# A change to a kernel

A Trainium2 kernel in raw Bass. Each change is traced through the code before it is run; then its result is given, and at the end why.

## The inputs

From the reference program:

~~~python
D_MODEL = 1024
BATCH = 1
SEQ = 256
DEPTH = 1
MEM_LEN = 256
N_MIXERS = 4
GROUP_WIDTH = D_MODEL // N_MIXERS
N_HEADS = 4
HEAD_DIM = GROUP_WIDTH // N_HEADS
GLA_KEY_DIM = HEAD_DIM // 2
GLA_LOWRANK = 16
GLA_GATE_NORM = 16.0
GDN_CONV = 4
CHUNK = 64
ROPE_BASE = 10000.0
XATTN_HEADS = 4
XATTN_HEAD_DIM = D_MODEL // XATTN_HEADS
D_FF = 2816
FFN_CONV = 3
EPS = 1e-6
IN_SPLITS = (
    GROUP_WIDTH, GROUP_WIDTH, GROUP_WIDTH, GROUP_WIDTH,
    GROUP_WIDTH, GROUP_WIDTH, GROUP_WIDTH, N_HEADS, N_HEADS, GROUP_WIDTH,
    N_HEADS * GLA_KEY_DIM, N_HEADS * GLA_KEY_DIM, GROUP_WIDTH, GLA_LOWRANK, GROUP_WIDTH,
    GROUP_WIDTH, GROUP_WIDTH, GROUP_WIDTH, GROUP_WIDTH,
)
IN_WIDTH = sum(IN_SPLITS)
DEPTH_2 = 2
GRID_W = 64
CTX_LEN = 256
D_FF_2 = 2752
N_MOD = 9
D_FOURIER = D_MODEL // 2
FOURIER_CH = 128
FOURIER_GROUPS = D_FOURIER // FOURIER_CH
D_SGU = D_MODEL // 2
SGU_CH = 128
SGU_GROUPS = D_SGU // SGU_CH
CHUNK_2 = 128
HEAD_DIM_2 = 128
N_KV_HEADS = 2
def setup_inputs(seed=0):
    out = dict(first_inputs(seed))
    for name, value in second_inputs(seed + 1).items():
        if name != "x":
            out[name + "_2"] = value
    return out
def setup_inputs(seed=0):
    import zlib
    import numpy as np
    out = dict(_drawn_inputs(seed))
    spreads = {}
    factors = {'gdn_norm_w': 8.0,
     'gla_gk_bias': 8.0,
     'gla_norm_w': 8.0,
     'hgrn_norm_w': 8.0,
     'xattn_norm_w': 8.0,
     'mem_norm_w': 8.0,
     'ffn_norm_w': 3.953,
     'final_norm_w': 2.733,
     'ctx_2': 3.536,
     'g_ffn1_2': 5.278,
     'g_mix_2': 4.672,
     'g_ffn2_2': 5.176,
     'g_v_2': 8.0,
     'b_s_2': 8.0,
     'g_q_2': 8.0,
     'g_k_2': 8.0}
    for name, (base, spread) in spreads.items():
        noise = np.random.default_rng([zlib.crc32(name.encode()), seed]).standard_normal(out[name].shape)
        drawn = base * np.exp(spread * noise) if base else spread * noise
        out[name] = __import__('jax').numpy.asarray(drawn.astype(out[name].dtype))
    for name, factor in factors.items():
        out[name] = (out[name] * factor).astype(out[name].dtype)
    return out
~~~

## The kernel

This version passes the check below. Parts that the changes do not touch are left out, as marked.

~~~python
from contextlib import ExitStack
import numpy as np
import concourse.bass as bass
from concourse import mybir
F32 = mybir.dt.float32
F32R = mybir.dt.float32r
I32 = mybir.dt.int32
ACT = mybir.ActivationFunctionType
ALU = mybir.AluOpType
AX_X = mybir.AxisListType.X
P = 128
T = 256
D = 1024
KT = D // P
SLOTS = 3
CHUNK = 2048
EPS = 1e-6
# ... lines 18 to 30 left out
MODS_BEHIND = {
    "w_in_g": {3: (12, 2)},
    "wk": {3: (1, 1)},
    "wq": {3: (3, 2)},
# ... lines 35 to 48 stand in the diff
    return MODS_BEHIND.get(name, {}).get(c, (0, 1))[0]
class Job:
    def __init__(self, name, base, n, size, dram, packed_last=None):
        self.name, self.base, self.n, self.size, self.dram, self.packed_last = name, base, n, size, dram, packed_last
# ... lines 53 to 60 left out
class Step:
    def __init__(self, job, c):
        self.job, self.c = job, c
        self.g = job.base + c
        self.slot = self.g % SLOTS
        self.bank = 2 * self.slot
def steps(job):
    return [Step(job, c) for c in range(job.n)]
def build(nc, io, plan):
    jobs = {}
    sizes, sources = [], []
    for name, n, size, dram in plan:
        job = jobs[name] = Job(name, len(sizes), n, size, dram, io.get(f"{name}_last"))
# ... lines 74 to 79 left out
    for g in range(total):
        loads.append(("main", g))
        count = mods_after.get(g, 0)
# ... lines 83 to 86 left out
    with ExitStack() as ctx:
        def sb(name, shape, dt=F32, scope=ctx):
            return scope.enter_context(nc.sbuf_tensor(name, shape, dt))
        def sem(name):
            return ctx.enter_context(nc.semaphore(name))
        psum = ctx.enter_context(nc.psum_tensor("psum", [P, 8, 512], F32))
        raw = sb("raw", [P, SLOTS, CHUNK])
        w_hi = sb("w_hi", [P, SLOTS, CHUNK], F32R)
        w_lo = sb("w_lo", [P, SLOTS, CHUNK], F32R)
        xc = sb("xc", [P, KT, 2 * T])
        xn_hi = sb("xn_hi", [P, KT, 2 * T], F32R)
        xn_lo = sb("xn_lo", [P, KT, 2 * T], F32R)
        small = sb("small", [P, io["small"].shape[1]])
        ident = sb("ident", [P, P])
        ones = sb("ones", [P, P])
        rot = sb("rot", [P, P])
        row_sums = sb("row_sums", [P, 32])
        work = sb("work", [P, 8192])
        nrm = work[:, 0:KT * 2 * T].rearrange("p (k t) -> p k t", k=KT)
        rstd = sb("rstd", [P, 2 * T])
        mean = sb("mean", [P, 2 * T])
        mods = sb("mods", [P, 144, 2])
        gains = sb("gains", [P, 6, KT])
        scales = sb("scales", [P, 6, KT, 2])
# ... lines 111 to 114 left out
        X = slice(0, T)
        C = slice(T, 2 * T)
        XC = slice(0, 2 * T)
        cols = io["cols"]
        def col(name, k=0):
            return small[:, cols[name] + k:cols[name] + k + 1]
# ... lines 121 to 125 left out
        chunk_done = sem("chunk_done")
        evacuated = sem("evacuated")
        mod_act, mod_used, mod_rows, mod_turned, mod_taken, mod_scaled = (sem(x) for x in (
            "mod_inputs", "mod_chunk_used", "mod_rows_out", "mod_turned", "mod_columns_taken", "mod_scales"))
        def landed(load):
            at = place[load]
# ... lines 132 to 145 left out
        def split_hi(act, g):
            if g >= total:
                return
            slot, size = g % SLOTS, sizes[g]
# ... lines 150 to 153 left out
        def split_lo(dve, g):
            if g >= total:
                return
            slot, size = g % SLOTS, sizes[g]
            dve.wait_ge(hi_ready, g + 1)
            dve.tensor_tensor(w_lo[:, slot, 0:size], raw[:, raw_slot(("main", g)), 0:size], w_hi[:, slot, 0:size].bitcast(F32),
                              ALU.subtract).then_inc(lo_ready, 1)
# ... lines 161 to 163 left out
        def bank_free(pe, s):
            if s.g >= SLOTS:
                pe.wait_ge(evacuated, s.g + 1 - SLOTS)
        def three_passes(pe, out, lhs, rhs, first, last, group=False):
            (lh, ll), (rh, rl) = lhs, rhs
# ... lines 169 to 188 stand in the diff
                    after_chunk(s.c)
        def pe_token_major(pe, job, span, after_tile=None):
            for s in steps(job):
                bank_free(pe, s)
                pe.wait_ge(lo_ready, s.g + 1)
                for tt in range((span.stop - span.start) // P):
# ... lines 195 to 204 left out
        n_sq, n_added, n_sum, n_mean, n_guess, n_rstd, n_scaled, n_hi, n_lo = [sem(x) for x in (
            "norm_squares", "norm_squares_added", "norm_sums", "norm_mean", "norm_guess", "norm_rstd", "norm_scaled", "norm_hi", "norm_lo")]
        class Norm:
            made, scaled, split, squared, added = 0, 0, 0, 0, 0
            def __init__(self, span, scale, shift=None, out=None, tiles=1, direct=None, pool_low=False):
                self.pool_low = pool_low
                self.direct = direct or tiles
                self.tiles = tiles
                self.squared_base = Norm.squared
                Norm.squared += KT // tiles
                self.added_base = Norm.added
                Norm.added += KT - self.direct - 1
                self.j, self.span, self.scale, self.shift, self.out = Norm.made, span, scale, shift, out
                self.w = span.stop - span.start
                self.halves = self.w // T
                self.scaled_base, self.split_base = Norm.scaled, Norm.split
                Norm.made += 1
                Norm.scaled += KT * self.halves
                Norm.split += 0 if out is not None else KT * self.halves
# ... lines 224 to 226 left out
            def act_squares_after(self, act):
                def evac(s):
                    k = s.c * self.tiles
                    tile = slice(k, k + self.tiles)
                    act.wait_ge(evacuated, s.g + 1)
                    act.activation(nrm[:, tile, 0:self.w], xc[:, tile, self.span], ACT.Square).then_inc(n_sq, 1)
                return evac
# ... lines 234 to 239 left out
            def pe(self, pe):
                pe.wait_ge(n_added, self.added_base + KT - self.direct - 1)
                pe.matmul(psum[:, 6, 0:self.w], ones[:, :], nrm[:, 0, 0:self.w], start=True, stop=False)
                for k in range(KT - self.direct, KT):
                    pe.wait_ge(n_sq, self.squared_base + k // self.tiles + 1)
                    mm = pe.matmul(psum[:, 6, 0:self.w], ones[:, :], nrm[:, k, 0:self.w], start=False, stop=(k == KT - 1))
                mm.then_inc(n_sum, 1)
            def act_rest(self, act):
                self.act_guess(act)
                if self.out is None:
                    self.act_high(act, range(KT))
# ... lines 251 to 263 left out
            def dve(self, dve):
                self.dve_stats(dve)
                self.dve_scaled(dve, range(KT))
            def dve_stats(self, dve):
                m, r, j3 = mean[:, 0:self.w], rstd[:, 0:self.w], 3 * self.j
                tmp = work[:, 7168:7168 + self.w]
# ... lines 270 to 306 left out
            def ready(self, pe, k):
                pe.wait_ge(n_lo, self.split_base + (k + 1) * self.halves)
            def ready_at_first(self, pe):
                def before_k(s, k):
                    if s.c == 0:
                        self.ready(pe, k)
                return before_k
# ... lines 314 to 331 left out
            def __init__(self, eng, name):
                self.eng, self.name, self.n = eng, name, 0
# ... lines 334 to 344 left out
        def area(at, n, w=P):
# ... lines 346 to 373 left out
            o(dve.tensor_scalar(ang, ang, col("freq"), None, ALU.mult))
# ... lines 375 to 460 left out
        def newton(dve, o, y, v, tmp, result=None):
# ... lines 462 to 899 left out
        OSQ = [area(at, 2, T) for at in (768, 1792, 3072, 4608)]
        OSUM = [area(at, 2, T) for at in (1280, 0, 3584, 5120)]
        OTMP = [area(at, 2, T) for at in (2304, 2304, 4096, 5632)]
# ... lines 903 to 952 left out
        class Attention:
            units, heads_before = 0, 0
            def __init__(self, heads, parts, keys, q, k, v, scales=None, ready=None):
                self.heads, self.parts, self.keys, self.q, self.k, self.v = heads, parts, keys, q, k, v
                self.scale, self.scales, self.ready = (parts * P) ** -0.5, scales, ready
                self.u0, self.h0 = Attention.units, Attention.heads_before
                Attention.units += 2 * heads
                Attention.heads_before += heads
# ... lines 961 to 995 left out
            def act(self, act):
# ... lines 997 to 1007 left out
                for u in range(2 * self.heads):
# ... lines 1009 to 1011 left out
                    scale = self.scale if self.scales is None else self.scales[:, u:u + 1]
                    act.activation(PROB[u % 2][:, 0:self.keys], psum[:, SCORES[u % 3], 0:self.keys], ACT.Exp, scale=scale,
                                   bias=at_col[:, u % 2:u % 2 + 1], accum_out=at_col[:, 2 + u % 2:3 + u % 2]).then_inc(at_exp, 1)
# ... lines 1015 to 1020 left out
            def dve(self, dve):
# ... lines 1022 to 1027 left out
                def row_max(u):
                    dve.wait_ge(at_scores, self.u0 + u + 1)
                    top, bias = at_col[:, 4 + u % 2:5 + u % 2], at_col[:, u % 2:u % 2 + 1]
# ... lines 1031 to 1050 left out
        def win_pe(pe, job, c, before_k=None, midway=None):
# ... lines 1052 to 1054 left out
            n_tiles = 1 if job == "w_in_small" else 2
# ... lines 1056 to 1065 left out
        def win_evac(act, job, c):
            s = Step(jobs[job], c)
            act.wait_ge(chunk_done, s.g + 1)
            if job == "w_in_small":
                act.activation(zs[:, :], psum[:, s.slot, 0:T], ACT.Copy).then_inc(evacuated, 1)
            else:
                tile = WIN_TILES[job][c]
                act.activation(z[:, tile:tile + 2, :], one_bank(s.slot, T), ACT.Copy).then_inc(evacuated, 1)
        def run_act(act, job, evac, splits=True, counts=False):
            for s in steps(job):
                if splits:
                    split_hi(act, s.g + 2)
                if counts:
# ... lines 1079 to 1087 stand in the diff
                    dve.wait_ge(evacuated, job.base)
                    evac(s)
                if splits and last:
                    split_lo(dve, s.g + 2)
        def pairs_of(s, dst, w=2):
            return dst[:, s.c * w:s.c * w + w, :]
        def act_copy_to(act, dst, func=ACT.Copy, w=T):
            def evac(s):
                act.wait_ge(chunk_done, s.g + 1)
                act.activation(pairs_of(s, dst), psum[:, s.bank:s.bank + 2, 0:w], func).then_inc(evacuated, 1)
            return evac
        def act_tokens_to(act, dst, func=ACT.Copy):
            tiles = dst.shape[1]
            def evac(s):
                act.wait_ge(chunk_done, s.g + 1)
                at = s.c * 256
                out = dst[:, :, at:at + 256]
                got = psum[:, s.bank:s.bank + 2, :].rearrange("p b (n f) -> p (b n) f", f=256)[:, 0:tiles, :]
                act.activation(out, got, func).then_inc(evacuated, 1)
            return evac
        def dve_add_gated(dve, tiles, gate, halves):
            def evac(s):
                dve.wait_ge(chunk_done, s.g + 1)
                for n in range(tiles):
                    k = s.c * tiles + n
                    tile = slice(k, k + 1)
                    for h in range(halves):
                        t = slice(h * T, (h + 1) * T)
                        x, got = xc[:, tile, t], psum[:, s.bank + n:s.bank + n + 1, t]
                        if gate is None:
                            mm = dve.tensor_tensor(x, x, got, ALU.add)
                        else:
                            mm = dve.scalar_tensor_tensor(x, got, gate[:, tile, h], x, ALU.mult, ALU.add)
                mm.then_inc(evacuated, 1)
            return evac
# ... lines 1123 to 1127 left out
        h_lo = sb("h_lo", [P, HALF, 2 * T], F32R, scope=later)
        fbuf = [work[:, 4096 + i * 1024:4096 + (i + 1) * 1024].rearrange("p (n t) -> p n t", n=2) for i in range(SLOTS)]
        def packed(s):
            return s.job.packed_last is not None and s.c == s.job.n - 1
        class Feed:
            chunks = 0
            def __init__(self, name, norm, w, gate, conv=None):
# ... lines 1135 to 1151 stand in the diff
                        if s.c == 0 and k in (0, HALF - 1):
                            pe.wait_ge(ff_lo, base + (HALF - 1 if k == 0 else HALF))
# ... lines 1154 to 1160 stand in the diff
                    def evac(s):
                        b = fbuf[s.slot]
                        n = s.c + base
                        r = slice(0, HD if packed(s) else P)
                        act.wait_ge(chunk_done, s.g + 1)
                        if n >= 2:
                            act.wait_ge(ff_lo, n - 1)
                        if self.conv is None:
                            act.activation(b[r, 0, 0:self.w], psum[r, s.bank, 0:self.w], ACT.Silu).then_inc(ff_gate, 1)
                        else:
                            k = s.c + half * HALF
                            for i in range(2):
                                tap = col("ff_conv2", k + i * FF_TILES)
                                act.activation(b[:, i, 0:T], psum[:, s.bank + i, 0:T], ACT.Copy, scale=tap).then_inc(ff_tap, 1)
# ... lines 1175 to 1177 left out
                        act.wait_ge(evacuated, s.g + 1)
                        out = h_hi[r, s.c:s.c + 1, 0:self.w]
                        act.activation(out, b[r, 1:2, 0:self.w], ACT.Copy).then_inc(ff_hi, 1)
                        if not half and s.c == 6 and within_up is not None:
                            within_up()
                    run_act(act, job, evac, splits=self.conv is None)
# ... lines 1184 to 1190 stand in the diff
                    base, job = self.bases[half], jobs[f"{self.name}_up{half}"]
                    def evac(s):
                        b = fbuf[s.slot]
                        n = s.c + base
                        if self.conv is not None:
# ... lines 1196 to 1205 left out
                            up = b[:, 1, 0:T]
                        else:
                            up = psum[:, s.bank + 1, 0:self.w]
# ... lines 1209 to 1212 left out
                        if packed(s):
                            up = psum[:, s.bank, 0:self.w]
                        dve.tensor_tensor(b[r, 1, 0:self.w], b[r, 0, 0:self.w], up[up_r], ALU.mult).then_inc(evacuated, 1)
# ... lines 1216 to 1218 left out
                    if half and late is not None:
                        late()
                    add = dve_add_gated(dve, 1, self.gate, self.w // T)
                    def add_and(s):
                        add(s)
                        if not half and beside_down is not None:
# ... lines 1225 to 1231 stand in the diff
                    for s in steps(job):
                        if not half and s.c == 8 and within_up is not None:
                            within_up()
                        n = s.c + base
                        b = fbuf[s.slot]
# ... lines 1237 to 1240 left out
                        pool.tensor_tensor(lo, b[r, 1:2, 0:self.w], hi.bitcast(F32), ALU.subtract).then_inc(ff_lo, 1)
# ... lines 1242 to 1246 left out
        def mods_pe(pe, n):
            for m in range(mods_run[0], mods_run[0] + n):
                group, j = m // MOD_GROUP, m % MOD_GROUP
                if j == 0:
                    if m == 0:
                        pe.wait_ge(mod_act, 1)
                    else:
                        pe.wait_ge(mod_taken, group)
                pe.wait_ge(*landed(("mod", m)))
                for k in range(KT):
                    q = slice(32 * (k % 4), 32 * (k % 4) + 32)
                    mm = pe.matmul(psum[q, 7, 0:256], c_pad[:, k, C_AT - 2 * j:C_AT - 2 * j + 32],
                                   raw[:, raw_slot(("mod", m)), k * 256:(k + 1) * 256],
                                   start=(j == 0 and k < 4), stop=(j == MOD_GROUP - 1 and k >= 4), tile_position=(0, 32 * (k % 4)),
                                   skip_group_check=True)
                    if k >= 4:
                        mm.then_inc(mod_used, 1)
            mods_run[0] += n
        def mod_turn(pe):
            groups_turned[0] += 1
            pe.wait_ge(mod_rows, groups_turned[0])
            for n in range(2):
                mm = pe.matmul(psum[:, 7, 256 + 32 * n:288 + 32 * n], mrow[:, n * P:(n + 1) * P], row_sums[:, :], start=True, stop=True)
            mm.then_inc(mod_turned, 1)
        def mod_rows_out(dve):
            groups_rows[0] += 1
            dve.wait_ge(mod_used, 4 * MOD_GROUP * groups_rows[0])
            if groups_rows[0] > 1:
                dve.wait_ge(mod_turned, groups_rows[0] - 1)
            dve.tensor_copy(mrow[:, :], psum[:, 7, 0:256]).then_inc(mod_rows, 1)
        def mod_columns(dve):
            ln = groups_taken[0]
            groups_taken[0] += 1
            at = ln * 24
# ... lines 1281 to 1286 left out
            dve.wait_ge(mod_taken, ln + 1)
            dve.scalar_tensor_tensor(scales[:, ln, :, :], mods[:, at + 8:at + 16, :], 1.0,
                                     gains[:, ln, :].unsqueeze(2).to_broadcast([P, KT, 2]), ALU.add, ALU.mult).then_inc(mod_scaled, 1)
            if ln % 3 != 1:
                dve.tensor_scalar(mods[:, at + 16:at + 24, :], mods[:, at + 16:at + 24, :], 0.5, None, ALU.mult).then_inc(mod_scaled, 1)
# ... lines 1292 to 1297 stand in the diff
        class ContextNorm(Norm):
            def act_squares(self, act):
                act.wait_ge(ctx_in, 16)
                act.wait_ge(n_lo, ffn.split_base + KT)
                for k in range(0, KT, self.tiles):
                    act.activation(nrm[:, k:k + self.tiles, 0:T], xc[:, k:k + self.tiles, C], ACT.Square).then_inc(n_sq, 1)
        class FinalNorm(Norm):
            def __init__(self, scale, shift):
                super().__init__(X, scale, shift)
                self.w = 2 * T
            def act_squares_after(self, act):
                def evac(s):
                    act.wait_ge(evacuated, s.g + 1)
                    act.activation(nrm[:, s.c, 0:T], xc[:, s.c, X], ACT.Square, scale=col("final_norm_w", s.c)).then_inc(final_sq, 1)
                    act.activation(nrm[:, s.c, T:2 * T], xc[:, s.c, X], ACT.Square).then_inc(n_sq, 1)
                return evac
            def dve_stats(self, dve):
                m, r, j3 = mean[:, :], rstd[:, :], 3 * self.j
                tmp = work[:, 7168:7168 + 2 * T]
                dve.wait_ge(n_sum, self.j + 1)
                dve.tensor_scalar(m[:, C], psum[:, 6, C], 1.0 / D, EPS, ALU.mult, ALU.add).then_inc(final_mean, 1)
                dve.wait_ge(final_mean, 1)
                dve.scalar_tensor_tensor(m[:, X], m[:, C], D * EPS, psum[:, 6, X], ALU.mult, ALU.add).then_inc(n_mean, 1)
                dve.wait_ge(n_mean, self.j + 1)
                dve.wait_ge(n_guess, self.j + 1)
                dve.scalar_tensor_tensor(tmp, r, -0.5, r, ALU.mult, ALU.mult).then_inc(n_rstd, 1)
                dve.wait_ge(n_rstd, j3 + 1)
                dve.tensor_tensor(tmp, tmp, m, ALU.mult).then_inc(n_rstd, 1)
# ... lines 1326 to 1331 stand in the diff
        final_sq, final_mean, final_x, final_scale = (sem(x) for x in ("final_squares", "final_mean", "final_residual", "final_scale"))
        joint = small[:, cols["joint"]:cols["joint"] + KT]
        def final_gains(dve):
            w = small[:, cols["final_norm_w"]:cols["final_norm_w"] + KT]
            dve.scalar_tensor_tensor(joint, scales[:, 0, :, 0], D ** 0.5, w, ALU.mult, ALU.mult).then_inc(final_scale, 1)
            dve.wait_ge(final_scale, 1)
        def gate_of(ln):
            at = (ln // 3) * 72 + (ln % 3) * 24 + 16
            return mods[:, at:at + KT, :]
# ... lines 1341 to 1352 left out
        f_odd, f_clear = sem("fourier_odd_half"), sem("fourier_zeros")
        OUT_ORDER = (0, 1, 4, 5, 2, 6, 7, 3)
        OUT_READY = {0: 1, 1: 2, 4: 3, 2: 4, 6: 5, 3: 6}
        o_t = area(0, KT, 2 * T)
        mid = [area(4096 + i * 512, 2, T) for i in range(2)]
        vsq = work[:, 5120:7168].rearrange("p (n f) -> p n f", f=P)
        vst = work[:, 7168:7184]
        vst2, vst3 = work[:, 7184:7200], work[:, 7200:7216]
# ... lines 1361 to 1368 stand in the diff
            pe.wait_ge(evacuated, jobs["ab_u"].base + 1)
            pe.wait_ge(l0_tables_in, 16 * len(L0_TABLES))
            def channels(j):
# ... lines 1372 to 1399 left out
            for j in range(8):
# ... lines 1401 to 1406 left out
                    gating(1)
                if j in (2, 4, 6):
                    mods_pe(pe, 1)
# ... lines 1410 to 1416 stand in the diff
                act.dma_start(L0_TABLES[name][:], io[name]).then_inc(l0_tables_in, 16)
            run_act(act, jobs["ab_a"], act_copy_to(act, a_t, w=2 * T), counts=True)
            run_act(act, jobs["ab_v"], act_tokens_to(act, v_t, ACT.Gelu_apprx_tanh), counts=True)
            act.wait_ge(g_dve, 3)
            act.activation(vst2, vst, ACT.Abs_reciprocal_sqrt).then_inc(g_act, 1)
# ... lines 1422 to 1457 left out
            odd_out(6)
            fourier_high(2)
            odd_out(7)
# ... lines 1461 to 1468 stand in the diff
            run_dve(dve, jobs["ab_v"], None)
            n = 0
            def o(ins):
# ... lines 1472 to 1476 left out
            dve.wait_ge(evacuated, jobs["ab_v"].base + 2)
# ... lines 1478 to 1521 left out
            gated_product(1)
            low(2, slice(4, 6))
            halves(7)
# ... lines 1525 to 1531 stand in the diff
        qk_tmp = sb("qk_tmp", [P, 12, T], scope=l1)
        v2 = sb("v2", [P, 4, T], scope=l1)
        ax_cos, ax_sin = sb("ax_cos", [P, T], scope=l1), sb("ax_sin", [P, T], scope=l1)
        ax_in, r_sq, r_sum, r_mean, r_guess, r_dve, r_unit, r_turned, r_done = (sem(x) for x in (
            "axial_in", "keys_squares", "keys_sums", "keys_mean_squares", "keys_guess", "keys_dve", "keys_unit", "qk_turned", "qk_rotated"))
        s_sq, s_sum, s_mean, s_guess, s_dve = (sem(x) for x in (
# ... lines 1538 to 1543 left out
        k_all = qk12[:, 8:12, :].rearrange("p (h w) t -> p h (w t)", w=2)
        first = Norm(X, lambda k, h: col("mix_norm_w", k), direct=5)
        memory = Norm(C, lambda k, h: col("mem_norm_w", k), tiles=2, pool_low=True)
        cross = Norm(X, lambda k, h: col("xattn_norm_w", k), tiles=2)
# ... lines 1548 to 1555 stand in the diff
        feed1 = Feed("a1", n20, 2 * T, gate_of(0))
        feed2 = Feed("a2", n22, 2 * T, gate_of(2))
        feed3 = Feed("b1", n23, 2 * T, gate_of(3))
        feed4 = Feed("b2", n25, T, gate_of(5))
# ... lines 1560 to 1564 left out
        residual_in, mem_in, out_in, set_up = sem("residual_in"), sem("mem_in"), sem("out_stored"), sem("constants_set")
# ... lines 1566 to 1581 left out
        def _(pe):
# ... lines 1583 to 1675 left out
            pe.wait_ge(evacuated, jobs["wq"].base + jobs["wq"].n)
            att1.pe(pe)
            mods_pe(pe, mods_behind("wq", 3))
            pe.wait_ge(at_lo, att1.heads)
            pe_feature_major(pe, jobs["wo"], xn_hi, xn_lo, X)
# ... lines 1681 to 1701 stand in the diff
            def turn_queries(n):
                pe.wait_ge(evacuated, jobs["q2"].base + n + 1)
                if n:
                    pe.wait_ge(r_done, n)
                pe.matmul(bank(7 - n % 2), rot[:, :], qk12[:, 2 * n:2 * n + 2, :], start=True, stop=True).then_inc(r_turned, 1)
# ... lines 1707 to 1741 left out
        def _(act):
# ... lines 1743 to 1832 left out
            feed0.act(act, n20.act_squares_after(act), within_up=lambda: n20c.act_squares(act), before_down=lambda: n20c.act_guess(act),
                      beside_down=lambda s: n20c.act_high(act, range(s.c, s.c + 1)))
            n20.act_rest(act)
            feed1.act(act, n21.act_squares_after(act))
            branch_act(act, n21, n22)
            n22.act_rest(act)
# ... lines 1839 to 1847 stand in the diff
            run_act(act, jobs["k2"], keys, counts=True)
            act.wait_ge(evacuated, jobs["k2"].base + 1)
            act.activation(keys_tmp, keys4, ACT.Square).then_inc(r_sq, 1)
            def queries(s):
                if s.c == 1:
                    act.wait_ge(r_mean, 1)
                    act.activation(k_rstd, k_mean, ACT.Abs_reciprocal_sqrt).then_inc(r_guess, 1)
                act.wait_ge(chunk_done, s.g + 1)
# ... lines 1856 to 1870 left out
        def _(dve):
# ... lines 1872 to 1978 left out
            def context_tile(s):
                n20c.dve_scale(dve, s.c)
                if s.c:
                    n20c.dve_low(dve, s.c - 1)
            feed0.dve(dve, lambda: n20c.dve_low(dve, KT - 1), None, context_stats, context_tile)
# ... lines 1984 to 1996 stand in the diff
                nonlocal n
                n += 1
                ins.then_inc(r_dve, 1)
                dve.wait_ge(r_dve, n)
            def turned(x, b, at):
                dve.wait_ge(r_turned, at)
# ... lines 2003 to 2112 left out
def tiles_fm(w, n_tiles=2):
# ... lines 2114 to 2129 left out
def kernel(**inp):
# ... lines 2131 to 2135 left out
    def give(name, a):
        a = np.ascontiguousarray(a)
        arrays[f"in_{name}"] = a
        io[name] = nc.dram_tensor(f"in_{name}", a.shape, mybir.dt.from_np(a.dtype), kind="ExternalInput").ap()
    tables = shape_tables()
# ... lines 2141 to 2152 left out
    at = dict(zip(names, np.cumsum([0] + widths[:-1])))
# ... lines 2154 to 2177 left out
        for half in range(2):
# ... lines 2179 to 2185 left out
    give("ab_a", tiles_fm(ab[:, 0:512]))
    give("ab_u", tiles_fm(ab[:, 512:1024]))
    give("ab_v", tiles_tm(ab[:, 1024:1536]))
    give("ab_out", tiles_fm(inp["w_out_ab_2"][0]))
    qkv = inp["w_qkv_2"][0]
    give("q2", tiles_fm(qkv[:, 0:1024]))
    give("k2", tiles_fm(qkv[:, 1024:1280]))
# ... lines 2193 to 2235 left out
    io["out"] = nc.dram_tensor("out", (P, KT, T), F32, kind="ExternalOutput").ap()
# ... lines 2237 to 2240 left out
        jobs = []
        for half in range(2):
# ... lines 2243 to 2251 left out
~~~

## The check

Each version is built for the chip and then run in the instruction-level simulator with its race detector on. The run must end, and the outputs must be finite and agree with the reference within bounds. A version can fail by a data race, a semaphore race, a deadlock, NaN or inf, wrong values, a read of memory that it has not written, or a refusal by the build. The simulator fills memory that was never written with NaN and refuses most reads of bytes that still belong to an earlier tile.

## Change 1, to the kernel above

~~~diff
--- before.py
+++ after.py
@@ -35,14 +35,15 @@
     "wo": {3: (3, 2)},
     "ffn_down1": {7: (3, 2)},
     "a1_up0": {c: (1, 1) for c in (1, 3)},
-    "a1_up1": {c: (1, 1) for c in (2, 4, 6, 8)},
-    "a1_down1": {0: (1, 1), 1: (1, 1), 2: (1, 1), 3: (1, 1), 5: (1, 1), 7: (3, 2)},
+    "a1_up1": {c: (1, 1) for c in (1, 2, 4, 6, 8, 9)},
+    "a1_down1": {c: (1, 1) for c in (0, 1, 2, 3, 5, 7)},
     "ab_u": {1: (3, 2)},
-    "ab_out": {3: (3, 2)},
-    "a2_up0": {c: (1, 1) for c in (1, 2, 4, 6, 8, 9)},
-    "a2_down1": {7: (3, 2)},
+    "ab_out": {c: (1, 1) for c in (1, 3)},
+    "a2_up0": {c: (1, 1) for c in (1, 2, 4, 5, 6, 8, 9)},
+    "a2_up1": {c: (1, 1) for c in (3, 6, 9)},
+    "a2_down1": {c: (1, 1) for c in (2, 5, 7)},
     "b1_up0": {c: (1, 1) for c in (1, 3, 5, 7, 9)},
-    "b1_down0": {c: (1, 1) for c in (0, 2, 4, 6)},
+    "b1_down0": {2: (1, 1)},
     "v2": {0: (12, 2)},
 }
 def mods_behind(name, c):
@@ -169,20 +170,23 @@
             pe.matmul(out, lh, rh, start=first, stop=False, skip_group_check=group)
             pe.matmul(out, lh, rl, start=False, stop=False, skip_group_check=group)
             return pe.matmul(out, ll, rh, start=False, stop=last, skip_group_check=group)
-        def pe_feature_major(pe, job, act_hi, act_lo, span, n_tiles=2, k_tiles=KT, before_k=None, after_chunk=None, k_order=None):
+        def pe_feature_major(pe, job, act_hi, act_lo, span, n_tiles=2, k_tiles=KT, before_k=None, after_chunk=None, k_order=None, in_halves=None):
             k_order = k_order or tuple(range(k_tiles))
             for s in steps(job):
                 bank_free(pe, s)
                 pe.wait_ge(lo_ready, s.g + 1)
-                for k in k_order:
-                    if before_k is not None:
-                        before_k(s, k)
-                    for n in range(1 if packed(s) else n_tiles):
-                        w = slice((n * k_tiles + k) * P, (n * k_tiles + k + 1) * P)
-                        mm = three_passes(pe, psum[:, s.bank + n, 0:span.stop - span.start],
-                                          (w_hi[:, s.slot, w], w_lo[:, s.slot, w]),
-                                          (act_hi[:, k, span], act_lo[:, k, span]), k == k_order[0], k == k_order[-1])
-                mm.then_inc(chunk_done, 1)
+                if in_halves is not None and s.c in in_halves:
+                    in_halves[s.c](pe, s, act_hi, act_lo, n_tiles, k_tiles, k_order).then_inc(chunk_done, 1)
+                else:
+                    for k in k_order:
+                        if before_k is not None:
+                            before_k(s, k)
+                        for n in range(1 if packed(s) else n_tiles):
+                            w = slice((n * k_tiles + k) * P, (n * k_tiles + k + 1) * P)
+                            mm = three_passes(pe, psum[:, s.bank + n, 0:span.stop - span.start],
+                                              (w_hi[:, s.slot, w], w_lo[:, s.slot, w]),
+                                              (act_hi[:, k, span], act_lo[:, k, span]), k == k_order[0], k == k_order[-1])
+                    mm.then_inc(chunk_done, 1)
                 if s.c + 1 < job.n:
                     mods_pe(pe, mods_behind(job.name, s.c))
                 if after_chunk is not None:
@@ -1079,9 +1083,14 @@
                     act.wait_ge(evacuated, job.base)
                 if evac is not None:
                     evac(s)
-        def run_dve(dve, job, evac, splits=True):
+        def run_dve(dve, job, evac, splits=True, closing=None):
             for s in steps(job):
                 last = s.c == job.n - 1
+                if last and closing is not None:
+                    split_lo(dve, s.g + 2)
+                    dve.wait_ge(evacuated, job.base)
+                    closing(s)
+                    break
                 if splits and not last:
                     split_lo(dve, s.g + 2)
                 if evac is not None:
@@ -1135,17 +1144,18 @@
                 self.name, self.norm, self.w, self.gate, self.conv = name, norm, w, gate, conv
                 self.bases = [Feed.chunks, Feed.chunks + HALF]
                 Feed.chunks += FF_TILES
-            def pe(self, pe, halfway=None, late=None, before_down=None, within_down=None):
-                def after_down(c):
-                    if c == 1 and within_down is not None:
-                        within_down()
+            def pe(self, pe, halfway=None, late=None, before_down=None, closing=None):
                 for half in range(2):
                     if half and halfway is not None:
                         halfway()
                     base = self.bases[half]
                     up, down = jobs[f"{self.name}_up{half}"], jobs[f"{self.name}_down{half}"]
-                    norm_k = self.norm.ready_at_first(pe)
-                    pe_feature_major(pe, up, xn_hi, xn_lo, slice(0, self.w), before_k=norm_k if half == 0 else None)
+                    if half:
+                        pe_feature_major(pe, up, xn_hi, xn_lo, slice(0, self.w))
+                    elif self.w > T:
+                        pe_feature_major(pe, up, xn_hi, xn_lo, slice(0, self.w), in_halves={0: self.norm.pe_first})
+                    else:
+                        pe_feature_major(pe, up, xn_hi, xn_lo, slice(0, self.w), before_k=self.norm.ready_at_first(pe))
                     if half and late is not None:
                         late()
                     def hidden_k(s, k):
@@ -1154,7 +1164,7 @@
                     if not half and before_down is not None:
                         before_down()
                     pe_feature_major(pe, down, h_hi, h_lo, slice(0, self.w), n_tiles=1, k_tiles=HALF, before_k=hidden_k,
-                                     after_chunk=after_down if half else None)
+                                     in_halves={KT - 1: closing.pe_last} if half and closing is not None else None)
             def act(self, act, then, within_up=None, before_down=None, beside_down=None):
                 for half in range(2):
                     base, job = self.bases[half], jobs[f"{self.name}_up{half}"]
@@ -1184,7 +1194,7 @@
                     if not half and before_down is not None:
                         before_down()
                     run_act(act, jobs[f"{self.name}_down{half}"], then if half else beside_down)
-            def dve(self, dve, halfway=None, late=None, before_down=None, beside_down=None):
+            def dve(self, dve, halfway=None, late=None, before_down=None, beside_down=None, closing=None):
                 for half in range(2):
                     if half and halfway is not None:
                         halfway()
@@ -1225,7 +1235,8 @@
                             beside_down(s)
                     if not half and before_down is not None:
                         before_down()
-                    run_dve(dve, jobs[f"{self.name}_down{half}"], add_and)
+                    run_dve(dve, jobs[f"{self.name}_down{half}"], add_and,
+                            closing=closing.dve_last(dve, self.gate) if half and closing is not None else None)
             def pool(self, pool, within_up=None):
                 for half in range(2):
                     base, job = self.bases[half], jobs[f"{self.name}_up{half}"]
@@ -1292,6 +1303,142 @@
                 dve.wait_ge(mod_scaled, 2 * ln + 2 - (ln + 1) // 3)
             else:
                 dve.wait_ge(mod_scaled, 2 * ln + 1 - ln // 3)
+        half_done, half_added = sem("half_chunk_done"), sem("half_chunk_added")
+        class HalfNorm(Norm):
+            count = 0
+            def __init__(self, scale, shift, job, tiles=1):
+                super().__init__(XC, scale, shift, tiles=tiles)
+                self.job, self.i = job, HalfNorm.count
+                HalfNorm.count += 1
+                Norm.made += 1
+                Norm.squared += 1
+            def pe_sums(self, pe, h):
+                t = slice(h * T, (h + 1) * T)
+                pe.wait_ge(n_added, self.added_base + KT - self.direct - 1)
+                pe.matmul(psum[:, 6, t], ones[:, :], nrm[:, 0, t], start=True, stop=False)
+                pe.wait_ge(n_sq, self.squared_base + KT // self.tiles + h)
+                for k in range(KT - self.direct, KT):
+                    mm = pe.matmul(psum[:, 6, t], ones[:, :], nrm[:, k, t], start=False, stop=(k == KT - 1))
+                mm.then_inc(n_sum, 1)
+            def pe_last(self, pe, s, act_hi, act_lo, n_tiles, k_tiles, k_order):
+                for h in range(2):
+                    t = slice(h * T, (h + 1) * T)
+                    for n in range(n_tiles):
+                        for at, k in enumerate(k_order):
+                            if h and n == 0 and at == 5:
+                                self.pe_sums(pe, 0)
+                            w = slice((n * k_tiles + k) * P, (n * k_tiles + k + 1) * P)
+                            mm = three_passes(pe, psum[:, s.bank + h, n * T:(n + 1) * T], (w_hi[:, s.slot, w], w_lo[:, s.slot, w]),
+                                              (act_hi[:, k, t], act_lo[:, k, t]), at == 0, at == k_tiles - 1)
+                    if h == 0:
+                        mm.then_inc(half_done, 1)
+                return mm
+            def pe_first(self, pe, s, act_hi, act_lo, n_tiles, k_tiles, k_order):
+                for h in range(2):
+                    t = slice(h * T, (h + 1) * T)
+                    for k in k_order:
+                        if h == 0 and k == 2:
+                            self.pe_sums(pe, 1)
+                        pe.wait_ge(n_lo, self.split_base + h * KT + k + 1)
+                        for n in range(n_tiles):
+                            w = slice((n * k_tiles + k) * P, (n * k_tiles + k + 1) * P)
+                            mm = three_passes(pe, psum[:, s.bank + n, t], (w_hi[:, s.slot, w], w_lo[:, s.slot, w]),
+                                              (act_hi[:, k, t], act_lo[:, k, t]), k == 0, k == k_tiles - 1)
+                return mm
+            def act_square_half(self, act, h):
+                t, tile = slice(h * T, (h + 1) * T), slice(KT - self.tiles, KT)
+                act.activation(nrm[:, tile, t], xc[:, tile, t], ACT.Square).then_inc(n_sq, 1)
+            def act_squares_after(self, act):
+                each = super().act_squares_after(act)
+                def evac(s):
+                    if s.c < self.job.n - 1:
+                        each(s)
+                    else:
+                        act.activation(col("tables", self.j), col("freq"), ACT.Abs_reciprocal_sqrt)
+                        act.wait_ge(half_added, self.i + 1)
+                        self.act_square_half(act, 0)
+                return evac
+            def act_guess_half(self, act, h):
+                t = slice(h * T, (h + 1) * T)
+                act.wait_ge(n_mean, self.j + h + 1)
+                act.activation(rstd[:, t], mean[:, t], ACT.Abs_reciprocal_sqrt).then_inc(n_guess, 1)
+            def act_high_half(self, act, h, tiles):
+                t = slice(h * T, (h + 1) * T)
+                for k in tiles:
+                    act.wait_ge(n_scaled, self.scaled_base + h * KT + k + 1)
+                    act.activation(xn_hi[:, k, t], nrm[:, k, t], ACT.Identity, bias=self.shift(k, h)).then_inc(n_hi, 1)
+            def act_rest(self, act):
+                self.act_guess_half(act, 0)
+                self.act_high_half(act, 0, range(0, 2))
+                act.wait_ge(evacuated, self.job.base + self.job.n)
+                self.act_square_half(act, 1)
+                self.act_high_half(act, 0, range(2, 5))
+                self.act_guess_half(act, 1)
+                self.act_high_half(act, 0, range(5, KT))
+                self.act_high_half(act, 1, range(KT))
+            def dve_mean(self, dve, h):
+                t = slice(h * T, (h + 1) * T)
+                dve.wait_ge(n_sum, self.j + h + 1)
+                dve.tensor_scalar(mean[:, t], psum[:, 6, t], 1.0 / D, EPS, ALU.mult, ALU.add).then_inc(n_mean, 1)
+            def dve_newton(self, dve, h, step):
+                t = slice(h * T, (h + 1) * T)
+                m, r, tmp = mean[:, t], rstd[:, t], work[:, 7168 + h * T:7168 + (h + 1) * T]
+                at = 3 * (self.j + h) + step
+                if step == 0:
+                    dve.wait_ge(n_guess, self.j + h + 1)
+                    dve.scalar_tensor_tensor(tmp, r, -0.5, r, ALU.mult, ALU.mult).then_inc(n_rstd, 1)
+                elif step == 1:
+                    dve.wait_ge(n_rstd, at)
+                    dve.tensor_tensor(tmp, tmp, m, ALU.mult).then_inc(n_rstd, 1)
+                else:
+                    dve.wait_ge(n_rstd, at)
+                    dve.scalar_tensor_tensor(r, tmp, 1.5, r, ALU.add, ALU.mult).then_inc(n_rstd, 1)
+                    dve.wait_ge(n_rstd, at + 1)
+            def dve_scaled_half(self, dve, h, k):
+                t = slice(h * T, (h + 1) * T)
+                dve.scalar_tensor_tensor(nrm[:, k, t], xc[:, k, t], self.scale(k, h), rstd[:, t], ALU.mult, ALU.mult).then_inc(n_scaled, 1)
+            def dve_low_half(self, dve, h, k):
+                t = slice(h * T, (h + 1) * T)
+                dve.wait_ge(n_hi, self.split_base + h * KT + k + 1)
+                dve.scalar_tensor_tensor(xn_lo[:, k, t], nrm[:, k, t], self.shift(k, h), xn_hi[:, k, t].bitcast(F32),
+                                         ALU.add, ALU.subtract).then_inc(n_lo, 1)
+            def dve_add_half(self, dve, s, gate, h):
+                t = slice(h * T, (h + 1) * T)
+                for n in range(self.tiles):
+                    tile = slice(s.c * self.tiles + n, s.c * self.tiles + n + 1)
+                    mm = dve.scalar_tensor_tensor(xc[:, tile, t], psum[:, s.bank + h:s.bank + h + 1, n * T:(n + 1) * T], gate[:, tile, h],
+                                                  xc[:, tile, t], ALU.mult, ALU.add)
+                return mm
+            def dve_last(self, dve, gate):
+                def evac(s):
+                    dve.wait_ge(half_done, self.i + 1)
+                    self.dve_add_half(dve, s, gate, 0).then_inc(half_added, 1)
+                    self.dve_mean(dve, 0)
+                    for step in range(3):
+                        self.dve_newton(dve, 0, step)
+                    self.dve_scaled_half(dve, 0, 0)
+                    self.dve_scaled_half(dve, 0, 1)
+                    self.dve_low_half(dve, 0, 0)
+                    dve.wait_ge(chunk_done, s.g + 1)
+                    self.dve_add_half(dve, s, gate, 1).then_inc(evacuated, 1)
+                    for k in range(2, 5):
+                        self.dve_scaled_half(dve, 0, k)
+                        self.dve_low_half(dve, 0, k - 1)
+                    self.dve_mean(dve, 1)
+                    for k in range(5, KT):
+                        self.dve_scaled_half(dve, 0, k)
+                        self.dve_low_half(dve, 0, k - 1)
+                        self.dve_newton(dve, 1, k - 5)
+                    self.dve_low_half(dve, 0, KT - 1)
+                    self.dve_scaled_half(dve, 1, 0)
+                    for k in range(1, KT):
+                        self.dve_scaled_half(dve, 1, k)
+                        self.dve_low_half(dve, 1, k - 1)
+                    self.dve_low_half(dve, 1, KT - 1)
+                return evac
+        def modulated_halves(ln, job, tiles=1):
+            at = (ln // 3) * 72 + (ln % 3) * 24
+            return HalfNorm(lambda k, h: scales[:, ln, k, h:h + 1], lambda k, h: mods[:, at + k, h:h + 1], jobs[job], tiles)
         def modulated(ln, span, tiles=1, direct=None):
             at = (ln // 3) * 72 + (ln % 3) * 24
             return Norm(span, lambda k, h: scales[:, ln, k, h:h + 1], lambda k, h: mods[:, at + k, h:h + 1], tiles=tiles, direct=direct)
@@ -1326,6 +1473,22 @@
                 dve.wait_ge(n_rstd, j3 + 2)
                 dve.scalar_tensor_tensor(r, tmp, 1.5, r, ALU.add, ALU.mult).then_inc(n_rstd, 1)
                 dve.wait_ge(n_rstd, j3 + 3)
+            def pe_first(self, pe, s, act_hi, act_lo, n_tiles, k_tiles, k_order):
+                pe.wait_ge(n_lo, n20c.split_base + KT)
+                for h, t in ((1, C), (0, X)):
+                    for k in k_order:
+                        if h and k == 4:
+                            pe.wait_ge(final_sq, KT)
+                            self.pe(pe)
+                        if not h:
+                            self.ready(pe, k)
+                        for n in range(n_tiles):
+                            w = slice((n * k_tiles + k) * P, (n * k_tiles + k + 1) * P)
+                            mm = three_passes(pe, psum[:, s.bank + n, t], (w_hi[:, s.slot, w], w_lo[:, s.slot, w]),
+                                              (act_hi[:, k, t], act_lo[:, k, t]), k == 0, k == k_tiles - 1)
+                    if h:
+                        mods_pe(pe, mods_behind("ffn_down1", 7))
+                return mm
             def dve_residual(self, dve):
                 for k in range(KT):
                     dve.scalar_tensor_tensor(xc[:, k, X], xc[:, k, X], col("final_norm_w", k), rstd[:, C], ALU.mult, ALU.mult).then_inc(final_x, 1)
@@ -1361,8 +1524,8 @@
         l0_tables_in, f_mid, f_mid_out, f_sum, f_sum_out, g_dve, g_act, g_pe, o_hi, o_lo = (sem(x) for x in (
             "l0_tables_in", "fourier_channels", "fourier_channels_out", "fourier_tokens", "fourier_tokens_out", "gating_dve",
             "gating_rsqrt", "gating_mixed", "branch_hi", "branch_lo"))
-        def branch_pe(pe, norm, turn):
-            pe_feature_major(pe, jobs["ab_a"], xn_hi, xn_lo, XC, before_k=norm.ready_at_first(pe))
+        def branch_pe(pe, norm, turn, closing):
+            pe_feature_major(pe, jobs["ab_a"], xn_hi, xn_lo, XC, in_halves={0: norm.pe_first})
             turn()
             pe_token_major(pe, jobs["ab_v"], XC)
             pe_feature_major(pe, jobs["ab_u"], xn_hi, xn_lo, XC)
@@ -1410,7 +1573,7 @@
             def branches_k(s, k):
                 if s.c == 0 and k in OUT_READY:
                     pe.wait_ge(o_lo, OUT_READY[k])
-            pe_feature_major(pe, jobs["ab_out"], xn_hi, xn_lo, XC, before_k=branches_k, k_order=OUT_ORDER)
+            pe_feature_major(pe, jobs["ab_out"], xn_hi, xn_lo, XC, before_k=branches_k, k_order=OUT_ORDER, in_halves={3: closing.pe_last})
         def branch_act(act, norm, then):
             norm.act_rest(act)
             for name in L0_TABLES:
@@ -1461,8 +1624,7 @@
             gated_high(1)
             fourier_high(3)
             run_act(act, jobs["ab_out"], then.act_squares_after(act))
-        def branch_dve(dve, norm, rows_out, columns):
-            norm.dve(dve)
+        def branch_dve(dve, rows_out, columns, closing):
             rows_out()
             run_dve(dve, jobs["ab_a"], None)
             columns()
@@ -1525,7 +1687,7 @@
             low(3, 2)
             low(4, slice(6, 8))
             low(5, 3)
-            run_dve(dve, jobs["ab_out"], dve_add_gated(dve, 2, gate_of(1), 2))
+            run_dve(dve, jobs["ab_out"], dve_add_gated(dve, 2, gate_of(1), 2), closing=closing.dve_last(dve, gate_of(1)))
         l0.close()
         l1 = ctx.enter_context(ExitStack())
         qk12 = sb("qk12", [P, 12, T], scope=l1)
@@ -1548,8 +1710,8 @@
         ffn = Norm(X, lambda k, h: col("ffn_norm_w", k), tiles=2)
         n20c = ContextNorm(C, lambda k, h: scales[:, 0, k, 1:2], lambda k, h: mods[:, k, 1:2], tiles=4, direct=4)
         n20 = FinalNorm(lambda k, h: col("joint", k), lambda k, h: mods[:, k, 0:1])
-        n21 = modulated(1, XC)
-        n22, n23, n24 = modulated(2, XC, 2), modulated(3, XC), modulated(4, XC)
+        n21, n22 = modulated_halves(1, "a1_down1"), modulated_halves(2, "ab_out", 2)
+        n23, n24 = modulated_halves(3, "a2_down1"), modulated_halves(4, "b1_down1")
         n25 = modulated(5, X, 2)
         last = Norm(X, lambda k, h: col("g_final", k), out=nrm)
         feed0 = Feed("ffn", ffn, T, None, conv=True)
@@ -1681,21 +1843,14 @@
             ffn.pe(pe)
             mods_pe(pe, mods_behind("wo", 3))
             feed0.pe(pe, before_down=lambda: n20c.pe(pe))
-            pe.wait_ge(final_sq, KT)
-            n20.pe(pe)
-            mods_pe(pe, mods_behind("ffn_down1", 7))
-            feed1.pe(pe, lambda: mod_turn(pe))
-            n21.pe(pe)
+            feed1.pe(pe, lambda: mod_turn(pe), closing=n21)
             mods_pe(pe, mods_behind("a1_down1", 7))
-            branch_pe(pe, n21, lambda: mod_turn(pe))
-            n22.pe(pe)
+            branch_pe(pe, n21, lambda: mod_turn(pe), n22)
             mods_pe(pe, mods_behind("ab_out", 3))
-            feed2.pe(pe, lambda: mod_turn(pe))
-            n23.pe(pe)
+            feed2.pe(pe, lambda: mod_turn(pe), closing=n23)
             mods_pe(pe, mods_behind("a2_down1", 7))
-            feed3.pe(pe, late=lambda: mod_turn(pe))
-            n24.pe(pe)
-            pe_feature_major(pe, jobs["k2"], xn_hi, xn_lo, XC, before_k=n24.ready_at_first(pe))
+            feed3.pe(pe, late=lambda: mod_turn(pe), closing=n24)
+            pe_feature_major(pe, jobs["k2"], xn_hi, xn_lo, XC, in_halves={0: n24.pe_first})
             def turn_keys():
                 pe.wait_ge(r_unit, 1)
                 pe.matmul(bank(6), rot[:, :], kx, start=True, stop=True).then_inc(r_turned, 1)
@@ -1839,9 +1994,9 @@
             feed2.act(act, n23.act_squares_after(act))
             n23.act_rest(act)
             feed3.act(act, n24.act_squares_after(act))
+            n24.act_rest(act)
             act.dma_start(ax_cos[:, :], io["ax_cos"]).then_inc(ax_in, 16)
             act.dma_start(ax_sin[:, :], io["ax_sin"]).then_inc(ax_in, 16)
-            n24.act_rest(act)
             def keys(s):
                 act.wait_ge(chunk_done, s.g + 1)
                 act.activation(k_all, psum[:, s.bank:s.bank + 2, :], ACT.Copy).then_inc(evacuated, 1)
@@ -1984,13 +2139,10 @@
             n20.dve(dve)
             n20.dve_residual(dve)
             dve.wait_ge(final_x, KT)
-            feed1.dve(dve, lambda: mod_columns(dve), before_down=lambda: mod_rows_out(dve))
-            branch_dve(dve, n21, lambda: mod_rows_out(dve), lambda: mod_columns(dve))
-            n22.dve(dve)
-            feed2.dve(dve, lambda: mod_columns(dve), before_down=lambda: mod_rows_out(dve))
-            n23.dve(dve)
-            feed3.dve(dve, lambda: mod_rows_out(dve), lambda: mod_columns(dve))
-            n24.dve(dve)
+            feed1.dve(dve, lambda: mod_columns(dve), before_down=lambda: mod_rows_out(dve), closing=n21)
+            branch_dve(dve, lambda: mod_rows_out(dve), lambda: mod_columns(dve), n22)
+            feed2.dve(dve, lambda: mod_columns(dve), before_down=lambda: mod_rows_out(dve), closing=n23)
+            feed3.dve(dve, lambda: mod_rows_out(dve), lambda: mod_columns(dve), closing=n24)
             run_dve(dve, jobs["k2"], None)
             n = 0
             def o(ins):
~~~

### Trace

1. The hunks in order.
 - `MODS_BEHIND`: mod chunks redistributed over a1, ab, a2 and b1 jobs.
 - `pe_feature_major`: new `in_halves` path replaces the k loop for chosen chunks.
 - `run_dve`: `closing` replaces `evac` on the last chunk.
 - `Feed.pe/dve`: chunk 0 through `norm.pe_first` when `w > T`, down chunk 7 through `closing.pe_last`; `within_down` removed.
 - `HalfNorm`: semaphores `half_done`, `half_added`; bank 6 halves, `mean`, `rstd`, `nrm`, `work[7168:7680]`, `col("tables", j)`.
 - `FinalNorm.pe_first`; `branch_*` signatures; norm objects; PE, ACT and DVE main sequences; ax DMAs after `n24.act_rest`.

2. Mod count. Old entries touched: a1_up1 4, a1_down1 5+(3,2), ab_u, ab_out (3,2), a2_up0 6, a2_down1 (3,2), b1_up0 5, b1_down0 4. The first number of each pair is the count returned by `mods_behind`. Old sum: a1_up1 4; a1_down1 5+3=8; ab_out 3; a2_up0 6; a2_down1 3; b1_down0 4; total 28. New sum: 6+6+2+7+3+3+1 = 28. The total agrees.

3. Group positions. Turns happen between jobs. MOD_GROUP is not printed, but `C_AT - 2 * j` with 32 rows and 144 columns of mods over 6 groups suggest 12 per group (24 tiles of 128 columns, 256 columns per chunk: 12 chunks). Is every group complete before its `rows_out`? Unchanged a1_up0 gives 2. Group 1 in the old code: a1_up0 2, and `mods_behind("ffn_down1",7)` 3, wo 3, wq 3, wk 1 give 12 before feed1's turn at halfway: wk1+wq3+wo3+ffn3+a1_up0 2 = 12. Group 2: old a1_up1 4 + a1_down1 8 = 12; new 6+6 = 12. Group 3: old ab_u 3 + j loop 3 + ab_out 3 + … = 9, a2_up0 6 would give 15; `turn` in feed2 is halfway, after a2_up0, so 3+3+3+6 = 15.

4. That count needs resolving. The j loop `if j in (2, 4, 6): mods_pe(pe, 1)` adds 3, and ab_u has chunk 1 as its last: ab_u is 512 columns wide with 256 per chunk, so 2 chunks. `mods_pe(pe, mods_behind(job.name, s.c))` skips the last chunk; the ab_u count is perhaps called in the left-out lines 1372 to 1406. If it is not called there, 3+3+6 = 12. With it, 15. New: j loop 3, ab_out 2, a2_up0 7 gives 12 without ab_u. Old and new agree at 12 either way, as 3+6 = 2+7 = 9. Group 4: a2_down1 3 old, b1_up0 5, b1_down0 4 = 12; new a2_up1 3, a2_down1 3, b1_up0 5, b1_down0 1 = 12. a2_up1 lies after the halfway turn, so its first chunk waits on `mod_taken`, issued by feed2's `mod_columns` at DVE halfway. Consistent.

5. When does each of the new last-chunk mods run? a1_down1 7, ab_out 3 and a2_down1 7 are called explicitly after the job. FinalNorm calls ffn_down1 7 inside `pe_first` after the second half (h is 0 for X, so `if h` is true in the C pass). It runs once, after the C half. `pe_first` is called for a1_up0 chunk 0, then `mods_behind("a1_up0", 0)` is 0. Order is ffn 3, then a1_up0's. Placement of loads follows `mods_after`, whose order is by chunk g. Mod loads sit in the loads list after main chunk ffn_down1 7, and PE consumes them after part of a1_up0 chunk 0. Does a raw slot reuse cycle arise? Loads later than these mods wait for `mod_used`; chunk a1_up0 0 and others must already be loaded or be behind them. The MODS pair (3, 2) carries a second number, an offset.

6. Test that for deadlock. The C half of a1_up0 chunk 0 needs a1_up0 0's split. In the old code the mods preceded that chunk on PE; now they follow its C half. If a1_up0 0's load lay behind a mod load needing the slot of one of these mods, PE would block. `SLOTS` is 3, and `raw` has that many slots. A mod's slot is freed by `mod_used`; main raw slots by the split. Offset 2 places the loads later than by 1, so the load of chunk g+1 likely precedes the mods. The lines deciding this are left out; no cycle is shown.

7. FinalNorm readiness. `pe.wait_ge(n_lo, n20c.split_base + KT)` covers the context half C. For h=1, the `if h and k == 4` branch waits `final_sq` >= 8 and runs `self.pe(pe)`, needing `n_sq` and `n_added`. The C half does not depend on n20's statistics, so no cycle. Bank 6 of n20 versus chunk banks 0 to 5: disjoint. For h=0, `self.ready(pe,k)` waits `split_base + (k+1)*halves`; FinalNorm's constructor uses X, so halves is 1. Closed.
 The X half uses `start=True` at k=0 in the bank holding the finished C half. The PSUM page says `first_mm` clears bits, not data, across the bank; C is complete, so its data stay. Order C whole then X whole is safe.

8. `HalfNorm.pe_first` likewise: h=0 columns 0:256 over all k, both banks, then h=1. But `pe_sums(1)` falls at h==0, k==2, in bank 6, not those banks. In `pe_sums(1)`, start=True clears bank 6 bits while half 0 sum was finished. Bank 6 collision: DVE `dve_mean(0)` reads bank 6 after `n_sum >= j+1`; PE writes half 1 later. Is it ordered? PE's sums(1) follows `n_lo >= split_base+2` (k=1), which follows mean(0) through scaled, high and low. The wait at k=1 precedes k=2. Closed.
 `pe_last`: half 0 to bank `s.bank`, half 1 to `s.bank+1`. DVE reads half 0's bank while PE writes the other: distinct. With two tiles, n=0 in columns 0:256 completes before n=1 starts. Does bank_free cover bank+1? `evacuated` of s.g-3 freed both.

9. `pe_sums(0)` sits at h=1, n=0, k index 5. It waits `n_sq >= squared_base + KT//tiles + 0`. The ACT square of half 0 is the eighth of 8 increments for tiles 1 (seven `each`, then one). Half 1 is the ninth; `Norm.squared += 1` accounts for it. For tiles 2: three plus one is 4. `direct=None` gives direct=tiles, so `added` is KT-2 for tiles 1: tiles 1 to 6. The pool or DVE adder's lines 234 to 239 are left out, but it uses tiles before the last direct and `n_added` KT-direct-1 = 6. nrm 0 sums tiles 0..6 and tile 7 is direct. Right for both halves.
 Is `in` half 0 squared over nrm tile 7 only? Yes.

10. `half_done`: PE increments after h=0; DVE waits i+1. Count i order n21, n22, n23, n24: creation order left to right, and use order the same. `jobs` names valid. `Norm.made` gains 2 per HalfNorm, so j for n21 is n20.j+1, n22.j = n21.j+2. `n_sum`, `n_mean`, `n_guess` each get two increments. n_rstd `at = 3*(j+h)+step`: step 1 waits 3(j+h)+1, step 2 +2, final +3. Correct. n25 and last follow. Are norms constructed in use order? n20c then n20 is old.
 `split` base: XC halves 2, +16; per-half indexes h*8+k match.

11. n_scaled and DVE/ACT order. DVE emits scaled(0,0), (0,1), low(0,0), add half 1, then 2,3,4 with low 1,2,3, `mean(1)`, 5,6,7 with low 4,5,6, low 7, then half 1. ACT: guess 0, high 0..1, waits evacuated, square 1, high 2..4, guess 1, high 5.. . low(0,0) waits n_hi 1. `low(0,k-1)` for k=4 waits high 3. mean(1) waits n_sum, from PE sums(1), which needs n_lo 2 and square 1: both available, since low(0,1) precedes mean(1). PE sums(1) at k=2 before the n_lo wait for k=2. Needs the split of the next job's chunk 0: `split_hi/lo(s.g+2)`. PE chunk 0 of the next job is g+1, split during the previous chunk. For closing, `split_lo(g+2)` is issued before the closing. It waits `hi_ready >= g+3`; ACT issues `split_hi(g+2)` before its evac in run_act. And w_lo slot (g+2)%3 = (g-1)%3 is free after chunk g-1. Fine.
 guess(1) needs mean(1), preceded by low(0,3), which needs high(3): issued before. k=5: low(0,4) needs high 4, before guess 1. Newton(1,0) needs guess 1: ACT issues guess 1 then high 5. k=6: low(0,5) high 5. No cycle.

12. WAR on nrm. scaled(0,0) overwrites `nrm[:,0,0:T]`, read by PE sums(0): ordered by n_sum. scaled(0,7) overwrites half 0 tile 7, likewise. Half 1: sums(1) read nrm half 1 tile 0 and the direct tiles; scaled(1,0) follows n_sum j+2. Square 1 writes the direct tiles of nrm half 1 after evacuated, before. The adder's writes to `nrm[:,0]` both halves precede n_added.
 Overwriting other tiles of nrm against the adder's reads: covered by n_added through sums(0).
 xn_hi overwritten by act_high(0,·) while PE still reads it? For feeds, PE's last up chunk precedes the down job; a down chunk completion implies it. For ab_out, act operands ARE `xn_hi, xn_lo`: `pe_feature_major(pe, jobs["ab_out"], xn_hi, xn_lo, XC, ..., in_halves={3: closing.pe_last})`. n22 high(0,0) writes `xn_hi[:,0,0:T]` after DVE scaled(0,0), after sums(0), which PE issues in half 1 — half 1 reads only T:2T columns. Half 0 reads finished by `half_done`. low(0,0) writes `xn_lo[:,0,0:T]`: also half 0. High(1,·) comes after chunk_done. Closed.

13. fbuf and work. `work[7168:7680]` is tmp; fbuf i=2 covers 6144:7168; disjoint. nrm is work 0:4096. In ab_out, `o_t`, mid and vst live in work; old n22 used squares there with the same timing, except for the last chunk. But tmp 7168 half 0 is touched before ab_out completes; vst users end before o_lo. `rstd`/`mean` are free.

14. The added ACT line writes `col("tables", self.j)` with `col("freq")` as input: a scratch column in `small`. Does "tables" have enough width? `self.j` for n21 to n24 exceeds several: norms first, memory, cross, ffn, n20c, n20 give j 0..5, so n21=6, n22=8, n23=10, n24=12. The name `tables` appears in no hunk; no hunk changes `names` or `widths` in lines 2141 to 2152. The diff leaves the left-out lines alone, so the column name must already exist, or a KeyError follows. The old code may warm tables with `col("tables", self.j)` in lines 251 to 263, where an equal j would be used; then width was sized for old j maximum: first..last = 0..12 (n21..n24 = 6..9, n25 10, last 11). With new `made`, n25.j=14, last.j=15. If the width were exactly 12, columns 12, 14 and 15 would fall into a neighbour or beyond. The width line is not printed.

15. Same-bank collision at bank 6: `turn_keys` and mod banks 7: `pe_last` chunks with slot 2 use banks 4 and 5. FinalNorm `self.pe` writes bank 6 after n20c's stats were read. Closed by n_lo. The keys' `bank(6)` follows r_unit. `branch_pe` channels use of banks follows ab_u's first chunk evacuated; `turn()` after ab_a. Row `mod_rows_out` for branch now runs after DVE n21 closing. a1_down1 mods behind 7 run after PE job; no cycle, as DVE closing needs PE sums(1) inside ab_a chunk 0, after mods_pe for chunk 7. Those mods belong to group 2, whose start needed `mod_taken`, done at feed1 halfway. Closed. For b1, feed3 `late` columns come before down. n22 needs scales of group 2, waited in `columns` during ab_a.

16. DVE after closing: `run_dve` waits only `evacuated >= job.base` for xc hazards; dve_add_half writes xc tile 7 half 0, scaled(0,7) reads it on DVE later, with ACT's square via half_added and PE n_sum between. Half 1: scaled(1,7) follows mean(1), which depends on evacuated through ACT. Closed. Tiles 0..6 adds: scaled(0,0) reads after n_added. Closed.

17. Forecast: the printed orders hold. The riskiest new access is n22's write of `xn_hi[:, k, 0:T]` during ab_out, closed by `half_done` and `n_sum`. The residual risk is the width of `tables` and raw ring placement, both on left-out lines.

Verdict before the run: it passes the check (chance of passing: 69 in 100).

### Result

The version passed the check. It also gave the right result on a Trainium2 chip.

## Why change 1 passed

A near version failed with a data race:

~~~text
RaceCondition: Single-core race (core 0)
WRITE(ax_sin) without proper synchronization with prior op READ(h_lo) which is PE instruction #10105, but this WRITE is only synchronized with PE instructions through #10094. The current op is SDMA packets on HWDGE queue of Activation (qActDynamicHW) engines 0,1,2,3,4,5,6,7,8,9,10,11,12,13,14,15 (#8 on engine 0).
Prior Instruction I-11551 :  PE Matmult out=[dt.float32@psum_set+2560:[[4096, 128], [1, 256]]] in=[dt.float32r@h_lo_set+1792:[[5632, 128], [1, 256]], dt.float32r@w_hi_set+4480:[[6144, 128], [1, 128]]] start_tensor_calc=False stop_tensor_calc=False tile_size=(128, 128) tile_position=(0, 0) 
[cut]
~~~

From that version to this one:

~~~diff
--- before.py
+++ after.py
@@ -1995,7 +1995,7 @@
             n23.act_rest(act)
             feed3.act(act, n24.act_squares_after(act))
+            n24.act_rest(act)
             act.dma_start(ax_cos[:, :], io["ax_cos"]).then_inc(ax_in, 16)
             act.dma_start(ax_sin[:, :], io["ax_sin"]).then_inc(ax_in, 16)
-            n24.act_rest(act)
             def keys(s):
                 act.wait_ge(chunk_done, s.g + 1)
~~~

The weakest point is the table load into `ax_cos` and `ax_sin`. The message shows `ax_sin` overlapping `h_lo`, so the load must follow PE's last read in `b1_down1`. Before the change, ACT's square for the last chunk waited for `evacuated`, which follows `chunk_done`. That protected the DMAs even ahead of `n24.act_rest(act)`.

The new last `evac` waits only for `half_added`, which covers half 0, while `pe_last` still reads `h_lo` for half 1. In the near version the DMAs stood there. Its prior op fits half 1:
- `h_lo_set+1792` is 3·512+256, tile 3 of half 1.
- `psum_set+2560` is 5·512, bank 5, which is `s.bank + 1` for slot 2.
- `w_hi_set+4480` is 2·2048+3·128.

PE was known only through #10094, against a read at #10105.

Here `n24.act_rest(act)` comes first, and holds `act.wait_ge(evacuated, self.job.base + self.job.n)`. DVE raises that count after waiting for `chunk_done`, so every `h_lo` read is over before the loads issue. The rule, from the message and the code: a DMA over reused bytes that another engine read last needs a wait that covers the last reader. The DMA page of the Trainium skill puts such waits on the issuing sequencer.

The trace in hindsight. The forecast was right, but the deciding order was never tested: step 1 lists "ax DMAs after `n24.act_rest`" and no later step asks why. Steps 8, 11 and 12 soundly close the bank 6, wait-cycle and `xn_hi` risks.

False steps:
- Step 2: "Old entries touched" lists `ab_u` and `b1_up0`, which the diff leaves as they were; the two sums of 28 rightly leave them out.
- Step 9: half 0 squared over "tile 7 only" holds for `tiles` 1. For n22, with `tiles` 2, `slice(KT - self.tiles, KT)` is tiles 6 and 7.
- Step 4: "agree at 12 either way". Its own count with `ab_u` is 15; only the equality of 3+6 and 2+7 holds.
- Step 5: "after the second half". The pass with `if h` true is C, the first.
- Step 14: "appears in no hunk". The added line has `col("tables", self.j)`. Also "first..last = 0..12": by its own list last was 11.

Steps 4, 6, 9 and 14 leaned on left-out lines. The pass shows no deadlock from mod placement, and no build error or wrong result from `tables`; its width stays unprinted.

To carry over. When a job's last chunk is split in halves and the old completion wait becomes a half-chunk wait, check each later DMA on that queue whose destination reuses bytes the job reads, and find the full-chunk wait ahead of it.
